# A change to a kernel

A Trainium2 kernel in raw Bass. Each change is traced through the code before it is run; then its result is given, and at the end why.

## The inputs

From the reference program:

~~~python
D_MODEL = 1024
BATCH = 1
SEQ = 512
DEPTH = 1
HEAD_DIM = 128
MIX_WIDTH = D_MODEL
GDN_WIDTH = MIX_WIDTH // 2
RET_WIDTH = MIX_WIDTH - GDN_WIDTH
GDN_HEADS = GDN_WIDTH // HEAD_DIM
RET_HEADS = RET_WIDTH // HEAD_DIM
SHORT_CONV = 4
FFN_CONV = 3
D_FF = ((8 * D_MODEL // 3 + 255) // 256) * 256
CHUNK = 64
RET_ROPE_BASE = 10000.0
EPS = 1e-6
IN_SPLITS = (GDN_WIDTH, GDN_WIDTH, GDN_WIDTH, GDN_WIDTH, GDN_HEADS, GDN_HEADS,
             RET_WIDTH, RET_WIDTH, RET_WIDTH, RET_WIDTH)
IN_COLS = 4 * GDN_WIDTH + 2 * GDN_HEADS + 4 * RET_WIDTH
DEPTH_2 = 2
HEAD_DIM_2 = 64
Q_HEADS = 8
KV_HEADS = 2
GROUP = Q_HEADS // KV_HEADS
ATTN_WIDTH = Q_HEADS * HEAD_DIM_2
KV_WIDTH = KV_HEADS * HEAD_DIM_2
WINDOW = 128
BLOCK = 128
POOL_WIDTH = D_MODEL - ATTN_WIDTH
POOL_WINDOWS = (2, 4, 8, 16)
POOL_GROUPS = len(POOL_WINDOWS)
POOL_GC = POOL_WIDTH // POOL_GROUPS
EVEN_IN = ATTN_WIDTH + 2 * KV_WIDTH + ATTN_WIDTH + POOL_WIDTH + POOL_WIDTH
CONV_WIDTH = D_MODEL
CONV_K = 31
def setup_inputs(seed=0):
    out = dict(first_inputs(seed))
    for name, value in second_inputs(seed + 1).items():
        if name != "x":
            out[name + "_2"] = value
    return out
def setup_inputs(seed=0):
    import zlib
    import numpy as np
    out = dict(_drawn_inputs(seed))
    spreads = {}
    factors = {'gdn_norm_w': 4.504, 'mlp_norm_w': 2.939, 'a_sinks_2': 3.802, 'c_ln_b_2': 4.766}
    for name, (base, spread) in spreads.items():
        noise = np.random.default_rng([zlib.crc32(name.encode()), seed]).standard_normal(out[name].shape)
        drawn = base * np.exp(spread * noise) if base else spread * noise
        out[name] = __import__('jax').numpy.asarray(drawn.astype(out[name].dtype))
    for name, factor in factors.items():
        out[name] = (out[name] * factor).astype(out[name].dtype)
    return out
~~~

## The kernel

This version passes the check below. Parts that the changes do not touch are left out, as marked.

~~~python
import math
from contextlib import ExitStack
import numpy as np
import concourse.bass as bass
from concourse import mybir
P = 128
S = 512
D = 1024
KT = D // P
NB = S // P
H = 4
GW = H * P
# ... lines 13 to 23 left out
CK = 31
# ... lines 25 to 31 left out
VECS = [("attn_norm_w", 8), ("mlp_norm_w", 8), ("final_norm_w", 8), ("pre0", 8), ("pre1", 8),
        ("post0", 8), ("post1", 8), ("pool_scale", 4), ("dw_b", 8), ("ln_g", 8), ("ln_b", 8),
        ("gdn_norm_w", 1)]
VEC_AT, _n = {}, 0
for _name, _rows in VECS:
    VEC_AT[_name] = _n
    _n += _rows
NVEC = _n
U1, U2, U3, U4, U5, U6, U7, U8 = 0, 32, 40, 84, 108, 126, 134, 158
# ... lines 41 to 54 left out
QUADS = (U1, U2, U6, U7)
POOL_SQUARES = 5
# ... lines 57 to 83 left out
def build(nc, a, const, out, x_t):
    ctx = ExitStack()
    with ctx:
# ... lines 87 to 89 left out
        def sem(name):
            return ctx.enter_context(nc.semaphore(name))
        RAW = at("raw", [P, 2, KT, 256], F32, 0)
        WH = at("w_hi", [P, 4, 4, P], F32R, 16384)
        WL = at("w_lo", [P, 4, 4, P], F32R, 24576)
        XA = at("x_a", [P, KT, 2, S], F32R, 32768)
        AR = 65536
        G = 204800
        IDENT = at("ident", [P, P], F32, G)
# ... lines 99 to 101 left out
        VEC = at("vec", [P, NVEC], F32, G + 5120)
        GCW = at("gdn_conv", [P, 4, 12], F32, G + 5120 + 352)
        MCW = at("mlp_conv", [P, 3, 44], F32, G + 5664)
        DCW = at("dw_conv", [P, CK, KT], F32, G + 6208)
# ... lines 106 to 108 left out
        ROWS = at("rows", [P, 6, P], F32, AR)
        V = at("v", [P, H, S], F32, AR + 16384)
        RV = at("ret_v", [P, H, NB, P], F32, AR + 24576)
        XTOK = at("x_tok", [P, NB, D], F32, AR + 32768)
        XT = at("x_t", [P, KT, S], F32, AR + 16384)
# ... lines 114 to 137 left out
        SC = at("scratch", [P, 4, S], F32, AR + 124960)
# ... lines 139 to 203 left out
        REST = at("x_by_token", [P, NB, D], F32, A3)
        YTOK = at("y_by_token", [P, NB, D], F32, A3 + 57344)
        WPOST = at("post_w", [P, D], F32, A3 + 75776)
        PS = ctx.enter_context(nc.psum_tensor("ps", [P, 8, S], F32))
# ... lines 208 to 212 left out
        RLN = LSQ[:, 0, :]
        raw_in = [sem("raw_in0"), sem("raw_in1")]
        w_hi, w_lo = sem("w_hi_ready"), sem("w_lo_ready")
        half_done = sem("half_done")
        bank_free = sem("bank_free")
        op_src, op_hi, op_lo = sem("op_src"), sem("op_hi"), sem("op_lo")
        sq_ready, acc_done = sem("sq_ready"), sem("acc_done")
        sqw_ready, accw_done = sem("weighted_sq_ready"), sem("weighted_acc_done")
        pre0_mean, pre0_rstd = sem("pre0_mean_ready"), sem("pre0_rstd_ready")
# ... lines 222 to 227 stand in the diff
        par_filled, par_ready = sem("par_filled"), sem("par_ready")
        ones_ready = sem("ones_ready")
        conv_ready, silu_done = sem("gdn_conv_ready"), sem("gdn_silu_done")
        ab_split, ab_filled, ab_rows = sem("ab_split"), sem("ab_filled"), sem("ab_rows")
        abt_filled, abt_ready, rcol_ready = sem("abt_filled"), sem("abt_ready"), sem("rcol_ready")
        sp_in, sp_done, gb_ready = sem("softplus_in"), sem("softplus_exp"), sem("g_beta_ready")
        sqk, ssq_filled, r4_ready = sem("kq_squares"), sem("kq_ssq_filled"), sem("kq_norm_ready")
        kq_normed, gu_ready = sem("kq_normed"), sem("gu_ready")
        gc_filled, gc_ready, lb_ready = sem("gc_filled"), sem("gc_ready"), sem("lb_ready")
# ... lines 237 to 280 left out
        def vec(name, k=0):
            c = VEC_AT[name] + k
            return VEC[:, c:c + 1]
        @block.sync
        def _(sp):
            def rows(w, r0, n, c0):
                return w[r0:r0 + n * P, bass.ds(c0, 256)].rearrange("(k p) c -> p k c", p=P)
            def free_slot(p):
                sp.wait_ge(w_lo, split_when_free(p))
            def wide_pair(p, w, r0, c0):
                for k in (0, 2):
                    sp.dma_start(RAW[:, p % 2, 2 * k:2 * k + 4, :].rearrange("p (k t) c -> p k (t c)", t=2),
                                 w[r0 + k * P:r0 + (k + 2) * P, c0:c0 + 512]
                                 .rearrange("(k p) c -> p k c", p=P)).then_inc(raw_in[p % 2], 16)
            def pair(p, slot, w, c0, r0=0, n=8):
                m = n // 2
# ... lines 297 to 326 stand in the diff
            sp.dma_start(ALD[:, 0:4], a["gdn_a_log"][0].rearrange("(a n) -> a n", a=1)
                         .broadcast_to([P, 4])).then_inc(c2_in, 16)
            sp.dma_start(ALD[:, 4:8], a["gdn_dt_bias"][0].rearrange("(a n) -> a n", a=1)
                         .broadcast_to([P, 4])).then_inc(c2_in, 16)
            sp.dma_start(MASK[:, :], const["masks"]).then_inc(c2_in, 16)
            sp.dma_start(CS[:, :, :], const["cos_sin"]).then_inc(c2_in, 16)
            sp.dma_start(DR[:, :, :], const["ret_decay"]).then_inc(c2_in, 16)
            sp.wait_ge(op_src, KT)
            sp.dma_start(x_t, XT[:, :, :]).then_inc(x_kept, 16)
# ... lines 336 to 338 left out
            for p in range(2, 16):
                free_slot(p)
                if wide(2 * p):
                    wide_pair(p, w_in, (p - 6) * 512, starts[6])
                else:
                    pair(p, p % 2, w_in, starts[p])
# ... lines 345 to 356 left out
            with sp.Fori(0, 11) as i:
                for s in range(2):
                    sp.wait_ge(w_lo, i * 8 + 4 * (U3 // 2 + s - 1))
                    pair(0, s, w_up, i * 256 + s * DFF)
            w_down = a["w_down"][0]
            with sp.Fori(0, 2) as i:
                for j in range(6):
                    sp.wait_ge(w_lo, i * 24 + 4 * (U4 // 2 + j - 1))
                    g = j % 3
                    pair(0, j % 2, w_down, i * 512 + 256 * (j // 3), r0=g * D, n=8 if g < 2 else 6)
            w5 = a["a_w_in_2"][0]
            for p in range(U5 // 2, U6 // 2):
# ... lines 369 to 378 left out
                if j == 1:
                    sp.wait_ge(half_done, 2 * U5)
                    sp.dma_start(ALI[:, :, :], const["alibi"]).then_inc(ali_in, 16)
                    sp.dma_start(PW[:, :, :], a["b_pool_w_2"][0].rearrange("g c d -> c g d")) \
                        .then_inc(ali_in, 16)
                    sp.dma_start(ITAB[:, :, :], const["inv_cnt"]).then_inc(ali_in, 16)
# ... lines 385 to 396 left out
            for p in range(U7 // 2, U7 // 2 + 8):
                free_slot(p)
                j = p - U7 // 2
                for ab in range(2):
                    sp.dma_start(RAW[:, p % 2, :, ab * P:(ab + 1) * P],
                                 w7[:, ab * D + j * P:ab * D + (j + 1) * P]
                                 .rearrange("(k p) c -> p k c", p=P)).then_inc(raw_in[p % 2], 16)
                if j == 2:
                    sp.wait_ge(op_src, 40)
                    sp.dma_start(WPOST[:, :], a["post_norm_2"][1:2, :].broadcast_to([P, D])) \
                        .then_inc(wpost_in, 16)
            for p in range(U7 // 2 + 8, U8 // 2):
                free_slot(p)
                pair(p, p % 2, w7, 2 * D + (p - U7 // 2 - 8) * 256)
# ... lines 411 to 444 left out
        def _(gp):
            def split_lo(n, later=0):
                gp.wait_ge(w_hi, later + n + 1)
                nc.gpsimd.tensor_tensor(ring_half(WL, n), raw_half(n), f32(ring_half(WH, n)), SUB) \
                    .then_inc(w_lo, 1)
            def unit(u):
                split_lo(2 * u)
                split_lo(2 * u + 1)
# ... lines 453 to 456 left out
            nc.gpsimd.memset(PAD[:, :, 0:3], 0.0).then_inc(ones_ready, 1)
            def add_squares(st, k0, k1, squares):
                if k0 == 0 and st > 0:
                    gp.wait_ge(rstd_ready, st)
                for k in range(k0, k1):
                    gp.wait_ge(sq_ready, squares_before(st) + k + 1)
                    if k == 0:
                        nc.gpsimd.tensor_copy(ACC[:, :], squares[:, 0, :]).then_inc(acc_done, 1)
                    else:
# ... lines 466 to 477 stand in the diff
            nc.gpsimd.tensor_tensor(LB[:, :, :], LOWER.unsqueeze(1).broadcast_to([P, 16, P]),
                                    BETA.unsqueeze(2).broadcast_to([P, 16, P]), MUL).then_inc(lb_ready, 1)
            unit(14)
            unit(15)
            unit(16)
            gp.wait_ge(dexp, 1)
            nc.gpsimd.tensor_tensor(T[:, :, :], T[:, :, :], UPPER.unsqueeze(1).broadcast_to([P, 16, P]),
                                    MUL).then_inc(dt_ready, 1)
            for u in range(17, U3):
                unit(u)
            with gp.Fori(0, 11) as i:
                for j in range(8):
                    split_lo(2 * U3 + j, i * 8)
            def tap_parts_made():
# ... lines 492 to 496 left out
                nc.gpsimd.tensor_copy(EYE32[:, :], IDENT[:, 0:32]).then_inc(tap_parts, 1)
                for r in range(1, 4):
                    gp.wait_ge(tap_parts, 4 + r)
                    nc.gpsimd.tensor_tensor(EYE32[:, :], EYE32[:, :], IDENT[:, 32 * r:32 * r + 32], ADD) \
                        .then_inc(tap_parts, 1)
                gp.wait_ge(tap_rounded, 1)
                nc.gpsimd.tensor_tensor(DCWL[:, 1:32, :], DCW[:, :, :], f32(DCWH[:, 1:32, :]), SUB) \
                    .then_inc(tap_parts, 1)
                gp.wait_ge(tap_parts, 9)
            def tap_weights(k):
                if k == 1:
                    gp.wait_ge(half_done, 2 * U7)
# ... lines 509 to 519 left out
            for u in range(U4, UNITS):
                split_lo(2 * u)
                split_lo(2 * u + 1)
# ... lines 523 to 532 left out
        def _(act):
# ... lines 534 to 542 left out
            def split_hi(n, i=None):
                p = unit_half(n)[0] // 2
                if n >= UNITS * 2:
                    return
                if i is None:
                    act.wait_ge(raw_in[p % 2], 16 * loads_before(p))
                    if n >= 4:
                        act.wait_ge(half_done, n - 3)
                else:
                    act.wait_ge(raw_in[p % 2], i * 32 + 16 * loads_before(p))
                    act.wait_ge(half_done, i * 8 + n - 3)
                nc.scalar.activation(ring_half(WH, n), raw_half(n), ACT.Copy).then_inc(w_hi, 1)
            def splits(u):
                if u not in QUADS and u - 1 not in QUADS:
                    split_hi(2 * u + 3)
                if u not in QUADS and u + 1 not in QUADS:
                    split_hi(2 * u + 4)
            def operand_hi(src, dst, scale):
                nc.scalar.activation(dst, src, ACT.Copy, scale=scale).then_inc(op_hi, 1)
            def square(st, k, src, dst):
                if k >= 2:
                    act.wait_ge(acc_done, squares_before(st) + k - 1)
                nc.scalar.activation(dst, src, ACT.Square).then_inc(sq_ready, 1)
            def stat(st):
                table(LN_EXP_SET)
                rstd(st)
            def rstd(st):
# ... lines 570 to 584 stand in the diff
                act.wait_ge(conv_ready, u + 1)
                d = KQ[:, u % 4, u // 4, :] if u < 8 else V[:, u - 8, :]
                nc.scalar.activation(d, d, ACT.Silu).then_inc(silu_done, 1)
            def values(c):
                act.wait_ge(tok_filled, 2 * c + 2)
                for h in range(H):
                    nc.scalar.activation(VB[:, h, :], PS[:, 5, h * P:(h + 1) * P], ACT.Copy,
                                         scale=BETA[:, 4 * c + h:4 * c + h + 1]).then_inc(tokv_ready, 1)
            def new_values(c):
# ... lines 594 to 623 left out
            def ret_operand(h):
                act.wait_ge(op_src, 8 + h + 1)
                operand_hi(RV[:, h, :, :].rearrange("p b i -> p (b i)"), XA[:, h, 0, :], 1.0)
            for u in range(U1, U2):
                if u == 15:
                    split_hi(34)
                else:
                    splits(u)
                if u == 0:
                    stat(0)
# ... lines 634 to 654 left out
                if u == 14:
# ... lines 656 to 660 left out
                    split_hi(33)
# ... lines 662 to 699 left out
                if u == 31:
                    weights_t(3)
                    act.wait_ge(half_done, 2 * U2)
# ... lines 703 to 709 left out
                    act.wait_ge(op_src, 12)
# ... lines 711 to 714 left out
            split_hi(2 * U2 + 2)
            split_hi(2 * U2 + 3)
# ... lines 717 to 721 left out
            def head_operand(h):
                act.wait_ge(op_src, 12 + h + 1)
                operand_hi(KQ[:, h, 1, :], XA[:, 4 + h, 0, :], 1.0)
            head_rstd(0)
            head_rstd(1)
            split_hi(2 * U2 + 4)
# ... lines 728 to 731 left out
            split_hi(2 * U2 + 5)
            head_operand(2)
            head_operand(3)
            def from_residual(k):
                act.wait_ge(bank_free, M2 + k + 1)
                operand_hi(RES[:, k, :], XB[:, k, 0, :], vec("mlp_norm_w", k))
# ... lines 738 to 744 left out
            split_hi(2 * U3 + 3)
            stat(1)
# ... lines 747 to 756 left out
            for j in range(4):
                if j > 0:
                    split_hi(2 * (U3 + j) + 3)
                split_hi(2 * (U3 + j) + 4)
                gate_and_product(j, 0)
            with act.Fori(0, 10) as i:
                for j in range(4):
                    split_hi(2 * (U3 + 4 + j) + 3, i)
                    split_hi(2 * (U3 + 4 + j) + 4, i)
                    gate_and_product(j, i * 2 + 2)
            def from_down(k):
                act.wait_ge(bank_free, M4 + k + 1)
                operand_hi(RES[:, k, :], XA[:, k, 0, :], vec("pre0", k))
# ... lines 770 to 772 left out
                nc.scalar.activation(SQW[:, k % 2, :], RES[:, k, :], ACT.Square, scale=vec("final_norm_w", k)) \
# ... lines 774 to 780 left out
            split_hi(2 * U5 + 1)
            from_down(KT - 2)
            split_hi(2 * U5 + 2)
            from_down(KT - 1)
            def final_rstd():
                table(LN_EXP_SET)
                act.wait_ge(stat_filled, 3)
                step(nc.scalar.activation(RFIN[:, :], PS[:, 7, :], ACT.Ln, bias=CB[:, 0:1], scale=1.0 / D))
# ... lines 789 to 801 left out
            for u in range(U5, U6):
# ... lines 803 to 826 left out
                if j == 9:
                    act.wait_ge(py_filled, 1)
                    for g in range(4):
                        nc.scalar.activation(PL[:, g, :], MX[:, g, :], ACT.Copy,
                                             scale=vec("pool_scale", g)).then_inc(py_taken, 1)
                    act.wait_ge(bank_free, M5 + 10)
                    nc.scalar.activation(GA[:, :, :], GA[:, :, :], ACT.Silu).then_inc(gate_done, 1)
                if j == 10:
                    for t in range(4):
                        act.wait_ge(op_src, 24 + t + 1)
# ... lines 837 to 841 left out
            split_hi(2 * U6 + 2)
            split_hi(2 * U6 + 3)
            act.wait_ge(bank_free, M5 + 18)
            nc.scalar.activation(GB[:, 3, :], GB[:, 3, :], ACT.Silu).then_inc(gate_done, 1)
            for g in range(4):
                act.wait_ge(op_src, 28 + g + 1)
                operand_hi(MIXF[:, 4 + g, :], XB[:, 4 + g, 0, :], 1.0)
            split_hi(2 * U6 + 4)
            split_hi(2 * U6 + 5)
            for u in range(U6, U7):
                splits(u)
                k = u - U6
                if k == 1:
                    nc.scalar.activation(DCWH[:, 1:32, :], DCW[:, :, :], ACT.Copy).then_inc(tap_rounded, 1)
# ... lines 856 to 859 left out
            act.wait_ge(half_done, 2 * U7)
            square(4, KT - 1, PS[:, (M6 + KT - 1) % 4, :], SQ3[:, 1, :])
            split_hi(2 * U7 + 2)
            rstd(4)
            split_hi(2 * U7 + 3)
            for k in range(KT):
                if k in (4, 5):
                    split_hi(2 * U7 + k)
                if k == 6:
                    split_hi(2 * U7 + 7)
                act.wait_ge(op_src, 32 + k + 1)
                operand_hi(RES[:, k, :], XA[:, k, 0, :], vec("pre1", k))
                nc.scalar.activation(SQ5[:, k, :], RES[:, k, :], ACT.Square).then_inc(sq_ready, 1)
                if k == 5:
                    split_hi(2 * U7 + 6)
# ... lines 875 to 896 left out
            def ln_tile(k):
                act.wait_ge(ln_in, k + 1)
                nc.scalar.activation(CV[:, k, :], CV[:, k, :], ACT.Silu, bias=vec("ln_b", k)).then_inc(ln_done, 1)
            def ln_operand(k):
                act.wait_ge(op_src, 40 + k + 1)
                operand_hi(CV[:, k, :], XB[:, k, 0, :], 1.0)
            for n in range(24):
                u = U7 + n
                if n >= 3:
                    split_hi(2 * u + 3)
                if n == 3:
                    stat(5)
# ... lines 909 to 914 left out
                if n >= 2:
                    split_hi(2 * u + 4)
# ... lines 917 to 929 left out
            split_hi(2 * U8 + 3)
            for k in range(3, KT + 1):
# ... lines 932 to 936 left out
                split_hi(2 * U8 + k + 1)
# ... lines 938 to 942 left out
            def square_by_token(g, b):
                if b < NB - 1:
                    act.wait_ge(y_done, 3 * g + b + 1)
                else:
                    act.wait_ge(half_done, 2 * U8 + 8 * (g + 1))
# ... lines 948 to 951 left out
            def deviation(b):
                act.wait_ge(yss_ready, b + 1)
                nc.scalar.activation(AS[:, 2, b:b + 1], AS[:, 1, b:b + 1], ACT.Sqrt, bias=CB[:, 0:1],
                                     scale=1.0 / D).then_inc(ysd_ready, 1)
# ... lines 956 to 959 left out
            for k in range(4):
                x_by_token(k)
                if k % 2 == 1:
                    split_hi(2 * U8 + 10 + k // 2)
            for b in range(NB):
                square_by_token(0, b)
            for k in range(4):
                split_hi(2 * U8 + 12 + k)
# ... lines 968 to 977 left out
        def _(dve):
# ... lines 979 to 985 left out
            def tile_done(u):
                dve.wait_ge(half_done, halves_when_done(u))
            def operand_lo(f, src, dst_lo, dst_hi, scale=1.0):
                dve.wait_ge(op_hi, f + 1)
                v.scalar_tensor_tensor(out=dst_lo, in0=src, scalar=scale, in1=f32(dst_hi), op0=MUL, op1=SUB) \
                    .then_inc(op_lo, 1)
            def accumulate(st, k, sq):
                n = squares_before(st) + k
                dve.wait_ge(sq_ready, n + 1)
                if k == 0:
                    v.tensor_copy(ACC[:, :], sq).then_inc(acc_done, 1)
                else:
                    dve.wait_ge(acc_done, n)
                    v.tensor_tensor(ACC[:, :], ACC[:, :], sq, ADD).then_inc(acc_done, 1)
            MX16 = MX.rearrange("p b (h i) -> p (b h) i", h=H)
            def lastdim(ap):
                return ap.unsqueeze(2).broadcast_to([P, 16, P])
# ... lines 1003 to 1027 stand in the diff
                x = PAD[:, u % 2, :]
                v.tensor_tensor(x[:, 3:3 + S], PS[:, u % 4, :], RSTD[:, :], MUL).then_inc(bank_free, 1)
                dve.wait_ge(bank_free, u + 1)
                step(v.tensor_scalar(d, x[:, 3:3 + S], GCW[:, 3, t:t + 1], None, MUL))
                for i in (2, 1):
                    step(v.scalar_tensor_tensor(out=d, in0=x[:, i:i + S], scalar=GCW[:, i, t:t + 1],
                                                in1=d, op0=MUL, op1=ADD))
                v.scalar_tensor_tensor(out=d, in0=x[:, 0:S], scalar=GCW[:, 0, t:t + 1], in1=d,
                                       op0=MUL, op1=ADD).then_inc(conv_ready, 1)
            SWAP = [i ^ 1 for i in range(32)]
            def rotate_tile(u):
# ... lines 1039 to 1043 left out
                v.stream_shuffle(SC[:, u % 2, :], PS[:, u % 4, :], SWAP).then_inc(bank_free, 1)
                dve.wait_ge(bank_free, u + 1)
                step(v.tensor_tensor(SC[:, u % 2, :], SC[:, u % 2, :], CS[:, 1, :], MUL))
                v.tensor_tensor(d, d, SC[:, u % 2, :], ADD).then_inc(rot_ready, 1)
            def level(l):
# ... lines 1049 to 1051 left out
                def part(bank, off):
                    return PS[:, bank, off:off + 256].rearrange("p (h b s) -> p h b s", h=H, s=s)
# ... lines 1054 to 1091 left out
            for u in range(U1, U2):
# ... lines 1093 to 1135 left out
                if u == 16:
# ... lines 1137 to 1143 left out
                    v.scalar_tensor_tensor(out=T[:, :, :], in0=T[:, :, :], scalar=-1.0,
                                           in1=IDENT[:, :].unsqueeze(1).broadcast_to([P, 16, P]),
# ... lines 1146 to 1158 left out
                elif u < 15:
                    pass
                elif u == 15:
# ... lines 1162 to 1170 left out
                elif u < 24:
# ... lines 1172 to 1181 left out
                if u == 30:
                    dve.wait_ge(rr_ready, 2)
                    for h in range(H):
# ... lines 1185 to 1188 left out
                        v.tensor_tensor(o, o, GT[:, h, :], MUL).then_inc(op_src, 1)
            for h in range(H):
                operand_lo(8 + h, RV[:, h, :, :].rearrange("p b i -> p (b i)"), XA[:, h, 1, :], XA[:, h, 0, :])
            for h in range(H + 1):
                if h < H:
                    dve.wait_ge(rr_ready, 2 + h + 1)
                    o = KQ[:, h, 1, :]
                    step(v.scalar_tensor_tensor(out=o, in0=o, scalar=vec("gdn_norm_w"), in1=RR[:, h, :],
# ... lines 1197 to 1199 left out
                    v.tensor_tensor(o, o, GT[:, 4 + h, :], MUL).then_inc(op_src, 1)
                if h >= 1:
                    operand_lo(12 + h - 1, KQ[:, h - 1, 1, :], XA[:, 3 + h, 1, :], XA[:, 3 + h, 0, :])
            def after_residual(k):
                operand_lo(16 + k, RES[:, k, :], XB[:, k, 1, :], XB[:, k, 0, :], vec("mlp_norm_w", k))
                accumulate(1, k, SQ2[:, k % 2, :])
# ... lines 1206 to 1214 left out
            dve.wait_ge(half_done, 2 * U3)
# ... lines 1216 to 1219 left out
            with dve.Fori(0, 11) as i:
                late[0] = i * PER
                for j in range(4):
                    dve.wait_ge(half_done, i * 8 + 2 * (U3 + j + 1))
# ... lines 1224 to 1226 left out
                    w = [MCW[:, q, bass.ds(t, 1)] for q in range(3)]
# ... lines 1228 to 1248 left out
            for k in range(KT):
                tile_done(U4 + 6 * (k // 2) + 4 + k % 2)
                v.tensor_tensor(RES[:, k, :], PS[:, (M4 + k) % 4, :], RES[:, k, :], ADD).then_inc(bank_free, 1)
                operand_lo(24 + k, RES[:, k, :], XA[:, k, 1, :], XA[:, k, 0, :], vec("pre0", k))
                accumulate(2, k, SQ4B[:, k % 2, :])
# ... lines 1254 to 1262 left out
            step(v.scalar_tensor_tensor(out=ACCW[:, :], in0=PS[:, 6, :], scalar=1.0 / D, in1=RFIN[:, :],
# ... lines 1264 to 1267 left out
            for k in range(KT):
                v.scalar_tensor_tensor(out=RES[:, k, :], in0=RES[:, k, :], scalar=vec("final_norm_w", k),
                                       in1=RFIN[:, :], op0=MUL, op1=MUL).then_inc(op_src, 1)
# ... lines 1271 to 1300 left out
            for u in range(U5, U6):
# ... lines 1302 to 1308 left out
                bank = PS[:, (M5 + n) % 4, :]
                dst = (QS[:, n, :] if n < 4 else KS[:, :] if n == 4 else SQ3[:, 0, :] if n == 5 else
                       GA[:, n - 6, :] if n < 10 else UPD[:, 0, 16:] if n < 14 else GB[:, n - 14, :])
                v.tensor_tensor(dst, bank, RSTD[:, :], MUL).then_inc(bank_free, 1)
# ... lines 1313 to 1315 left out
                if n == 16:
                    dve.wait_ge(ov_taken, 8)
                    dve.wait_ge(gate_done, 3)
                    for t in range(4):
                        v.tensor_tensor(MIXF[:, t, :], MIXF[:, t, :], GA[:, t, :], MUL).then_inc(op_src, 1)
                    for t in range(4):
                        operand_lo(32 + t, MIXF[:, t, :], XB[:, t, 1, :], XB[:, t, 0, :])
            dve.wait_ge(py_taken, 4)
            for g in range(5):
                if g < 4:
                    dve.wait_ge(gate_done, 4 + g)
                    v.tensor_tensor(MIXF[:, 4 + g, :], PL[:, g, :], GB[:, g, :], MUL).then_inc(op_src, 1)
                if g >= 1:
                    operand_lo(36 + g - 1, MIXF[:, 3 + g, :], XB[:, 3 + g, 1, :], XB[:, 3 + g, 0, :])
            def post(st, name, f, yt):
                dve.wait_ge(rstd_ready, st + 1)
                first = steps[0]
                def scaled_tile(k):
                    if k >= 2:
                        dve.wait_ge(op_src, 32 + k - 1)
                    v.scalar_tensor_tensor(out=yt[:, k % 2, :], in0=Y[:, k, :], scalar=vec(name, k),
# ... lines 1337 to 1339 left out
                for k in range(KT):
                    dve.wait_ge(dchain, first + k + 1)
                    v.tensor_tensor(RES[:, k, :], RES[:, k, :], yt[:, k % 2, :], ADD).then_inc(op_src, 1)
                    if k < KT - 1:
                        scaled_tile(k + 1)
                    dve.wait_ge(op_src, 32 + k + 1)
                    operand_lo(f + k, RES[:, k, :], XA[:, k, 1, :], XA[:, k, 0, :], vec("pre1", k))
            for k in range(KT):
                if k == KT - 1:
                    accumulate(4, k - 1, SQ3[:, (k - 1) % 2, :])
# ... lines 1350 to 1353 left out
                if 1 <= k < KT - 1:
                    accumulate(4, k - 1, SQ3[:, (k - 1) % 2, :])
            post(4, "post0", 40, YT)
# ... lines 1357 to 1401 left out
            def center(k):
                dve.wait_ge(dchain, steps[0])
                dve.wait_ge(cv_ready, k + 1)
                v.scalar_tensor_tensor(out=CV[:, k, :], in0=CV[:, k, :], scalar=vec("dw_b", k), in1=MEAN,
# ... lines 1406 to 1418 left out
            def ln_statistics():
                dve.wait_ge(lnsum_filled, 2)
                v.tensor_scalar(OFF, PS[:, 7, :], 1.0 / D, None, MUL).then_inc(off_ready, 1)
                dve.wait_ge(off_ready, 1)
                step(v.tensor_tensor(ACC[:, :], OFF, OFF, MUL))
                step(v.scalar_tensor_tensor(out=ACC[:, :], in0=PS[:, 6, :], scalar=1.0 / D, in1=ACC[:, :],
# ... lines 1425 to 1428 left out
            def ln_scaled(k):
                dve.wait_ge(rstd_ready, 7)
                v.scalar_tensor_tensor(out=CV[:, k, :], in0=CV[:, k, :], scalar=vec("ln_g", k),
                                       in1=RLN, op0=MUL, op1=MUL).then_inc(ln_in, 1)
            def ln_gated(k):
                dve.wait_ge(ln_done, k + 1)
                dve.wait_ge(gate_done, 7 + k + 1)
                v.tensor_tensor(CV[:, k, :], CV[:, k, :], GT3[:, k, :], MUL).then_inc(op_src, 1)
            def ln_low(k):
                dve.wait_ge(op_src, 40 + k + 1)
                operand_lo(48 + k, CV[:, k, :], XB[:, k, 1, :], XB[:, k, 0, :])
            for n in range(24):
# ... lines 1441 to 1443 left out
                if n in CONV_AFTER:
                    k = CONV_AFTER[n]
                    add_phases(k)
                    if k == 0:
                        dve.wait_ge(cv_ready, 1)
                        step(v.tensor_scalar(ACC[:, :], CV[:, 0, :], vec("dw_b", 0), None, ADD))
                    elif k == 1:
                        dve.wait_ge(cv_ready, 2)
                        v.scalar_tensor_tensor(out=ACC[:, :], in0=CV[:, 1, :], scalar=vec("dw_b", 1),
                                               in1=ACC[:, :], op0=ADD, op1=ADD).then_inc(shift_sum, 1)
                    elif k == 2:
# ... lines 1455 to 1462 left out
                    else:
# ... lines 1464 to 1466 left out
                        elif k == 4:
# ... lines 1468 to 1504 left out
            for b in range(NB + 1):
# ... lines 1506 to 1509 left out
                if b >= 1:
# ... lines 1511 to 1515 left out
                    y = YTOK[:, c, 512:D]
                    v.scalar_tensor_tensor(out=y, in0=y, scalar=AS[:, 3, c:c + 1], in1=REST[:, c, 512:D],
# ... lines 1518 to 1522 left out
        def _(pe):
            mm, tr = nc.tensor.matmul, nc.tensor.transpose
            def operand(f):
                pe.wait_ge(op_hi, f + 1)
                pe.wait_ge(op_lo, f + 1)
            def three(out, w_hi_, w_lo_, x_hi_, x_lo_, first, last):
                mm(out, w_hi_, x_hi_, start=first, stop=False)
                mm(out, w_hi_, x_lo_, start=False, stop=False)
                return mm(out, w_lo_, x_hi_, start=False, stop=last)
            def half_unit(n, out, X, k0, kn, first, last, fill=None, later=None):
                for s_ in (w_hi, w_lo):
                    pe.wait_ge(s_, n + 1 if later is None else later + (n + 1))
                for k in range(kn):
                    if fill is not None:
                        operand(8 * fill + k0 + k)
                    ins = three(out, WH[:, n % 4, k, :], WL[:, n % 4, k, :],
                                X[:, k0 + k, 0, :], X[:, k0 + k, 1, :],
                                first and k == 0, last and k == kn - 1)
                ins.then_inc(half_done, 1)
# ... lines 1542 to 1548 left out
            def four_halves(m, X, fill, k0):
                for k in range(2):
                    operand(8 * fill + k0 + k)
                    for j in range(4):
                        if k == 0:
                            if k0 == 0:
                                pe.wait_ge(bank_free, m + j - 3)
                            pe.wait_ge(w_hi, 2 * U7 + k0 + j + 1)
                            pe.wait_ge(w_lo, 2 * U7 + k0 + j + 1)
                        three(PS[:, (m + j) % 4, :], WH[:, j, k, :], WL[:, j, k, :],
                              X[:, k0 + k, 0, :], X[:, k0 + k, 1, :], k0 + k == 0, False)
                for j in range(4):
                    if k0 == 4 and j == 3:
                        pre1_stat()
                    for k in range(2, 4):
                        if j == 0:
                            operand(8 * fill + k0 + k)
                        ins = three(PS[:, (m + j) % 4, :], WH[:, j, k, :], WL[:, j, k, :],
                                    X[:, k0 + k, 0, :], X[:, k0 + k, 1, :], False, k0 + k == KT - 1)
                    ins.then_inc(half_done, 1)
            def unit(u, m, X, fill=None, later=None, mlater=None, midway=None):
                for q in QUADS:
                    if 0 <= u - q < 4:
                        if u == U7:
                            four_halves(m, X, fill, 0)
# ... lines 1574 to 1580 stand in the diff
                                half_unit(2 * q + j, PS[:, (m + j) % 4, :], X, 0, 4, True, False,
                                          fill if j == 0 else None)
                                if j == 0 and u == U2:
                                    deltanet_ssq()
                            if midway is not None:
                                stat(midway)
                        half_unit(2 * q + 4 + u - q, PS[:, m % 4, :], X, 4, 4, False, True,
                                  fill if u == q else None)
                        return
                if m >= 4:
                    pe.wait_ge(bank_free, m - 3 if mlater is None else mlater + (m - 3))
                out = PS[:, m % 4, :]
                half_unit(2 * u, out, X, 0, 4, True, False, fill, later)
                half_unit(2 * u + 1, out, X, 4, 4, False, True, fill, later)
            def wide_half(n, X, fill=None, last_of=None):
# ... lines 1596 to 1598 left out
                for s_ in (w_hi, w_lo):
                    pe.wait_ge(s_, n + 1)
                if fill is not None:
                    operand(8 * fill + k)
                w, wl = (r[:, n % 4, :, :].rearrange("p t c -> p (t c)") for r in (WH, WL))
                for b in range(NB):
# ... lines 1605 to 1607 left out
                    ins = three(PS[:, (m + b) % 4, :], xh, xl, w, wl, k == 0, k == KT - 1)
                    if k == KT - 1 and b < NB - 1 and last_of is not None:
                        ins.then_inc(last_of, 1)
                ins.then_inc(half_done, 1)
            def stat(st):
                pe.wait_ge(acc_done, squares_before(st) + 8)
                mm(PS[:, 7, :], ONES[:, :], ACC[:, :], start=True, stop=True).then_inc(stat_filled, 1)
# ... lines 1615 to 1622 left out
            def final_stats():
                stat(2)
# ... lines 1625 to 1628 left out
                for b in range(NB):
                    ins = mm(PS[:, 6, b:b + 1], RSTD[0:1, b * P:(b + 1) * P], ONES[0:1, 0:1],
                             start=True, stop=True)
                return ins
            def x_tile(k):
                if k >= 4:
                    pe.wait_ge(op_src, k - 3)
                for b in range(NB):
                    ins = tr(PS[:, 4 + k % 4, b * P:(b + 1) * P], XTOK[:, b, k * P:(k + 1) * P], IDENT[:, :])
# ... lines 1638 to 1657 stand in the diff
                if h == 0 or h == 2:
                    pe.wait_ge(rot_ready, 3 if h == 0 else 7)
                if h == 1 or h == 3:
                    pe.wait_ge(rot_ready, 4 if h == 1 else 8)
                def score(jb):
                    if 4 * h + jb >= 2:
                        pe.wait_ge(rs_ready, 4 * h + jb - 1)
                    mm(PS[:, 4 + jb % 2, 0:S - jb * P], RK[:, h % 2, jb * P:(jb + 1) * P],
                       RQ[:, h % 2, jb * P:], start=True, stop=True).then_inc(rs_filled, 1)
# ... lines 1667 to 1677 left out
            def level(l):
# ... lines 1679 to 1681 left out
                if l > 0:
                    for c in range(NB):
                        pe.wait_ge(upd_done, 4 * (l - 1) + c + 1)
                        for h in range(H):
                            ins = tr(PS[:, 4 + c, h * P:(h + 1) * P], TT[:, 4 * c + h, :], IDENT[:, :])
# ... lines 1687 to 1705 left out
            def by_token(c):
# ... lines 1707 to 1709 left out
                for j, bank in ((0, 4), (1, 5)):
                    for h in range(H):
                        src = KQ[:, h, 0, c * P:(c + 1) * P] if j == 0 else V[:, h, c * P:(c + 1) * P]
                        ins = tr(PS[:, bank, h * P:(h + 1) * P], src, IDENT[:, :])
# ... lines 1714 to 1757 left out
            for u in range(U1, U2):
                if 12 <= u < 16:
                    wide_half(2 * u, XA)
                    wide_half(2 * u + 1, XA)
                else:
                    unit(u, u, XA, fill=0 if u == 0 else None, midway=0)
                if u == 3:
                    pe.wait_ge(ab_split, 2)
                    pe.wait_ge(rstd_ready, 1)
                    for k in range(KT):
                        ins = three(PS[0:8, 7, :], ABH[:, k, :], ABL[:, k, :], XA[:, k, 0, :], XA[:, k, 1, :],
                                    k == 0, k == KT - 1)
                    ins.then_inc(ab_filled, 1)
                if u == 4:
                    pe.wait_ge(ab_rows, 1)
                    rstd_columns(1)
                    for c in range(NB):
                        ins = tr(PS[:, 7, 8 * c:8 * c + 8], AB[:, c * P:(c + 1) * P], IDENT[0:8, 0:8])
# ... lines 1776 to 1806 left out
                if u == 17:
                    pe.wait_ge(qkt_ready, 1)
                    pe.wait_ge(t2_ready, 1)
                    for a_ in range(16):
                        ins = tr(PS[:, 4 + a_ // 4, (a_ % 4) * P:(a_ % 4 + 1) * P], T[:, a_, :], IDENT[:, :])
# ... lines 1812 to 1849 left out
            for k in range(KT):
                unit(U2 + k, M2 + k, XA, fill=1 if k == 0 else None)
            unit(U3, M3, XB, fill=2)
            pe.wait_ge(rr_ready, 2 + H)
            stat(1)
# ... lines 1855 to 1861 left out
            with pe.Fori(0, 2) as i:
                for j in range(12):
# ... lines 1864 to 1871 left out
                    for hf in range(2):
                        half_unit(2 * (U4 + j) + hf, PS[:, m % 4, :], ACTS, 8 * g + kn * hf, kn,
                                  g == 0 and hf == 0, g == 2 and hf == 1, later=i * 24)
            def probs_t(j):
# ... lines 1876 to 1880 left out
                for t in range(4):
                    for w in range(1 if j < 2 else 0, 2):
                        ins = tr(PS[:, 6 + t // 2, (2 * (t % 2) + w) * P:(2 * (t % 2) + w + 1) * P],
                                 SB[:, j % 2, t, w * P:(w + 1) * P], IDENT[:, :])
# ... lines 1885 to 1904 left out
            for u in range(U5, U6):
                n = u - U5
                unit(u, M5 + n, XA, fill=3 if n == 0 else None)
# ... lines 1908 to 1910 left out
                if j == 0:
                    pe.wait_ge(bank_free, M5 + 6)
                    pe.wait_ge(rstd_ready, 4)
                    for b in range(NB):
                        ins = tr(PS[:, 7, b * P:(b + 1) * P], SQ3[:, 0, b * P:(b + 1) * P], IDENT[:, :])
# ... lines 1916 to 1963 left out
            for n in range(24):
                unit(U7 + n, m7(n), XA, fill=5 if n == 0 else None)
# ... lines 1966 to 1971 left out
            def x_by_token(k):
                if k >= 4:
                    pe.wait_ge(rest_taken, k - 3)
                for b in range(NB):
                    ins = tr(PS[:, REST_BANK[k % 4], b * P:(b + 1) * P], RES[:, k, b * P:(b + 1) * P],
                             IDENT[:, :])
# ... lines 1978 to 1989 left out
def constants():
# ... lines 1991 to 2008 left out
    return {
        "ident": np.eye(P, dtype=f),
# ... lines 2011 to 2016 left out
_INS = ["x", "attn_norm_w", "w_in", "gdn_conv_w", "gdn_a_log", "gdn_dt_bias", "gdn_norm_w", "w_out",
        "mlp_norm_w", "w_up", "mlp_conv_w", "w_down", "final_norm_w", "pre_norm_2", "post_norm_2",
        "a_w_in_2", "a_sinks_2", "b_pool_w_2", "b_pool_scale_2", "ab_w_out_2", "c_w_in_2", "c_dw_w_2",
        "c_dw_b_2", "c_ln_g_2", "c_ln_b_2", "c_w_out_2"]
def kernel(**inputs):
# ... lines 2022 to 2024 left out
    arrays, a, const = {}, {}, {}
# ... lines 2026 to 2029 left out
    for name, x in constants().items():
        arrays["const_" + name] = x
        const[name] = nc.dram_tensor("const_" + name, x.shape, F32, kind="ExternalInput").ap()
    out = nc.dram_tensor("result", (1, S, D), F32, kind="ExternalOutput").ap()
    x_t = nc.dram_tensor("x_by_feature", (P, KT, S), F32, kind="Internal").ap()
    build(nc, a, const, out, x_t)
    r = run(nc, [arrays], core_ids=[0])
    return r.results[0]["result"]
~~~

## The check

Each version is built for the chip and then run in the instruction-level simulator with its race detector on. The run must end, and the outputs must be finite and agree with the reference within bounds. A version can fail by a data race, a semaphore race, a deadlock, NaN or inf, wrong values, a read of memory that it has not written, or a refusal by the build. The simulator fills memory that was never written with NaN and refuses most reads of bytes that still belong to an earlier tile.

## Change 1, to the kernel above

~~~diff
--- before.py
+++ after.py
@@ -222,6 +222,7 @@
         stat_filled, rstd_ready = sem("stat_filled"), sem("rstd_ready")
         dchain, achain, gchain = sem("dve_step"), sem("act_step"), sem("pool_step")
         x_in, c_in, out_done = sem("x_in"), sem("const_in"), sem("out_done")
+        x_rest_in, vec_in, vec_filled = sem("x_rest_in"), sem("vec_in"), sem("vec_filled")
         c2_in, x2_in, ali_in = sem("const2_in"), sem("x2_in"), sem("alibi_in")
         x_kept, ident_in = sem("x_kept"), sem("ident_in")
         xt_filled = sem("xt_filled")
@@ -297,30 +298,12 @@
                 for k0, kn in ((0, m), (m, n - m)):
                     sp.dma_start(RAW[:, slot, k0:k0 + kn, :], rows(w, r0 + k0 * P, kn, c0)) \
                         .then_inc(raw_in[slot], 16)
+            w_in = a["w_in"][0]
             for b in range(NB):
-                sp.dma_start(XTOK[:, b, :], a["x"][0, b * P:(b + 1) * P, :]).then_inc(x_in, 16)
-            sp.dma_start(IDENT[:, :], const["ident"]).then_inc(ident_in, 16)
-            r = 0
-            srcs = {"pre0": a["pre_norm_2"][0], "pre1": a["pre_norm_2"][1],
-                    "post0": a["post_norm_2"][0], "post1": a["post_norm_2"][1],
-                    "attn_norm_w": a["attn_norm_w"][0], "mlp_norm_w": a["mlp_norm_w"][0],
-                    "final_norm_w": a["final_norm_w"], "pool_scale": a["b_pool_scale_2"][0],
-                    "dw_b": a["c_dw_b_2"][0], "ln_g": a["c_ln_g_2"][0], "ln_b": a["c_ln_b_2"][0],
-                    "gdn_norm_w": a["gdn_norm_w"][0]}
-            for name, n in VECS:
-                sp.dma_start(ROWS[r:r + n, 0, :], srcs[name].rearrange("(k p) -> k p", p=P)) \
-                    .then_inc(c_in, 16)
-                r += n
-            w_in = a["w_in"][0]
-            sp.dma_start(ROWS[0:48, 1, :], a["gdn_conv_w"][0].rearrange("i (t p) -> (i t) p", p=P)) \
-                .then_inc(c_in, 16)
-            mc = a["mlp_conv_w"][0].rearrange("i (t p) -> (i t) p", p=P)
-            dc = a["c_dw_w_2"][0, :, 0, :].rearrange("i (t p) -> (i t) p", p=P)
-            sp.dma_start(ROWS[0:66, 2, :], mc[0:66, :]).then_inc(c_in, 16)
-            sp.dma_start(ROWS[0:66, 5, :], mc[66:132, :]).then_inc(c_in, 16)
-            sp.dma_start(ROWS[0:124, 3, :], dc[0:124, :]).then_inc(c_in, 16)
-            sp.dma_start(ROWS[0:124, 4, :], dc[124:248, :]).then_inc(c_in, 16)
+                sp.dma_start(XTOK[:, b, 0:512], a["x"][0, b * P:(b + 1) * P, 0:512]).then_inc(x_in, 16)
             pair(0, 0, w_in, 512)
+            for b in range(NB):
+                sp.dma_start(XTOK[:, b, 512:D], a["x"][0, b * P:(b + 1) * P, 512:D]).then_inc(x_rest_in, 16)
             pair(1, 1, w_in, 768)
             sp.dma_start(ABR[:, :, :], w_in[:, 4 * GW:4 * GW + 8].rearrange("(k p) c -> p k c", p=P)) \
                 .then_inc(c2_in, 16)
@@ -466,12 +449,14 @@
                         gp.wait_ge(acc_done, squares_before(st) + k)
                         nc.gpsimd.tensor_tensor(ACC[:, :], ACC[:, :], squares[:, k % 2, :], ADD) \
                             .then_inc(acc_done, 1)
+            split_lo(0)
+            split_lo(1)
             add_squares(0, 0, 2, SC[:, 2:4, :])
-            split_lo(0)
+            split_lo(2)
             add_squares(0, 2, 4, SC[:, 2:4, :])
-            split_lo(1)
+            split_lo(3)
             add_squares(0, 4, POOL_SQUARES, SC[:, 2:4, :])
-            for u in range(1, 14):
+            for u in range(2, 14):
                 unit(u)
             gp.wait_ge(gb_ready, 1)
             gp.wait_ge(c2_in, 96)
@@ -570,15 +555,37 @@
                 act.wait_ge(stat_filled, st + 1)
                 step(nc.scalar.activation(RSTD[:, :], PS[:, 7, :], ACT.Ln, bias=CB[:, 0:1], scale=1.0 / D))
                 nc.scalar.activation(RSTD[:, :], RSTD[:, :], ACT.Exp, scale=-0.5).then_inc(rstd_ready, 1)
+            nc.scalar.dma_start(IDENT[:, :], const["ident"]).then_inc(ident_in, 16)
+            r = 0
+            srcs = {"pre0": a["pre_norm_2"][0], "pre1": a["pre_norm_2"][1],
+                    "post0": a["post_norm_2"][0], "post1": a["post_norm_2"][1],
+                    "attn_norm_w": a["attn_norm_w"][0], "mlp_norm_w": a["mlp_norm_w"][0],
+                    "final_norm_w": a["final_norm_w"], "pool_scale": a["b_pool_scale_2"][0],
+                    "dw_b": a["c_dw_b_2"][0], "ln_g": a["c_ln_g_2"][0], "ln_b": a["c_ln_b_2"][0],
+                    "gdn_norm_w": a["gdn_norm_w"][0]}
+            for name, n in VECS:
+                nc.scalar.dma_start(ROWS[r:r + n, 0, :], srcs[name].rearrange("(k p) -> k p", p=P)) \
+                    .then_inc(vec_in, 16)
+                r += n
+            nc.scalar.dma_start(ROWS[0:48, 1, :], a["gdn_conv_w"][0].rearrange("i (t p) -> (i t) p", p=P)) \
+                .then_inc(c_in, 16)
+            mc = a["mlp_conv_w"][0].rearrange("i (t p) -> (i t) p", p=P)
+            dc = a["c_dw_w_2"][0, :, 0, :].rearrange("i (t p) -> (i t) p", p=P)
+            nc.scalar.dma_start(ROWS[0:66, 2, :], mc[0:66, :]).then_inc(c_in, 16)
+            nc.scalar.dma_start(ROWS[0:66, 5, :], mc[66:132, :]).then_inc(c_in, 16)
+            nc.scalar.dma_start(ROWS[0:124, 3, :], dc[0:124, :]).then_inc(c_in, 16)
+            nc.scalar.dma_start(ROWS[0:124, 4, :], dc[124:248, :]).then_inc(c_in, 16)
             table(EXP_SET)
             act.wait_ge(par_ready, 1)
             act.wait_ge(ones_ready, 5)
             for k in range(KT):
                 act.wait_ge(op_src, k + 1)
                 operand_hi(XT[:, k, :], XA[:, k, 0, :], vec("attn_norm_w", k))
+                if k == 0:
+                    split_hi(0)
                 square(0, k, XT[:, k, :], SC[:, 2 + k % 2, :])
-                if k % 2 == 1:
-                    split_hi(k // 2)
+                if k in (0, 2, 4):
+                    split_hi(k // 2 + 1)
             split_hi(4)
             split_hi(5)
             def tile_silu(u):
@@ -1003,25 +1010,34 @@
             def x_tile(k):
                 dve.wait_ge(xt_filled, k + 1)
                 v.tensor_copy(XT[:, k, :], PS[:, 4 + k % 4, :]).then_inc(op_src, 1)
-            for k in range(4):
+            x_tile(0)
+            x_tile(1)
+            dve.wait_ge(vec_filled, 1)
+            v.tensor_copy(VEC[:, :], PS[:, 3, 0:NVEC]).then_inc(par_ready, 1)
+            dve.wait_ge(par_ready, 1)
+            x_tile(2)
+            def low(k):
+                dve.wait_ge(op_src, k + 1)
+                operand_lo(k, XT[:, k, :], XA[:, k, 1, :], XA[:, k, 0, :], vec("attn_norm_w", k))
+            low(0)
+            x_tile(3)
+            low(1)
+            low(2)
+            dve.wait_ge(par_filled, 1)
+            v.tensor_copy(GCW[:, :, :].rearrange("p a b -> p (a b)"), PS[:, 3, NVEC:NVEC + 48]) \
+                .then_inc(par_ready, 1)
+            v.tensor_copy(MCW[:, :, :].rearrange("p a b -> p (a b)"), PS[:, 3, NVEC + 48:NVEC + 180]) \
+                .then_inc(par_ready, 1)
+            low(3)
+            v.tensor_copy(DCW[:, :, :].rearrange("p a b -> p (a b)"), PS[:, 2, 0:248]).then_inc(par_ready, 1)
+            for k in range(4, KT):
                 x_tile(k)
-            dve.wait_ge(par_filled, 1)
-            v.tensor_copy(VEC[:, :], PS[:, 0, 0:NVEC]).then_inc(par_ready, 1)
-            v.tensor_copy(GCW[:, :, :].rearrange("p a b -> p (a b)"), PS[:, 0, NVEC:NVEC + 48]) \
-                .then_inc(par_ready, 1)
-            v.tensor_copy(MCW[:, :, :].rearrange("p a b -> p (a b)"), PS[:, 0, NVEC + 48:NVEC + 180]) \
-                .then_inc(par_ready, 1)
-            v.tensor_copy(DCW[:, :, :].rearrange("p a b -> p (a b)"), PS[:, 1, 0:248]).then_inc(par_ready, 1)
+                low(k)
+                if k >= POOL_SQUARES:
+                    accumulate(0, k, SC[:, 2 + k % 2, :])
             dve.wait_ge(par_ready, 4)
             fw, p0 = (VEC[:, VEC_AT[n]:VEC_AT[n] + KT] for n in ("final_norm_w", "pre0"))
             v.tensor_tensor(p0, p0, fw, MUL)
-            for k in range(KT):
-                if k < 4:
-                    x_tile(k + 4)
-                dve.wait_ge(op_src, k + 1)
-                operand_lo(k, XT[:, k, :], XA[:, k, 1, :], XA[:, k, 0, :], vec("attn_norm_w", k))
-                if k >= POOL_SQUARES:
-                    accumulate(0, k, SC[:, 2 + k % 2, :])
             def conv_tile(u):
                 t = {0: 4, 1: 0, 2: 8}[u // 4] + u % 4
                 d = KQ[:, u % 4, u // 4, :] if u < 8 else V[:, u - 8, :]
@@ -1574,7 +1590,10 @@
                             four_halves(m, X, fill, 4)
                         if q == U7:
                             return
-                        if u == q:
+                        if u == U1:
+                            input_quad()
+                            stat(midway)
+                        elif u == q:
                             for j in range(4):
                                 if m >= 4:
                                     pe.wait_ge(bank_free, m + j - 3)
@@ -1638,20 +1657,43 @@
                 ins.then_inc(xt_filled, 1)
             pe.wait_ge(x_in, 16 * NB)
             pe.wait_ge(ident_in, 16)
-            for k in range(4):
-                x_tile(k)
-            pe.wait_ge(c_in, 16 * 17)
             pe.wait_ge(ones_ready, 5)
-            c = 0
-            for slot, n, bank in ((0, NVEC, 0), (1, 48, 0), (2, 66, 0), (5, 66, 0), (3, 124, 1), (4, 124, 1)):
+            x_tile(0)
+            x_tile(1)
+            pe.wait_ge(vec_in, 16 * 12)
+            tr(PS[:, 3, 0:NVEC], ROWS[0:NVEC, 0, :], IDENT[0:NVEC, 0:NVEC]).then_inc(vec_filled, 1)
+            x_tile(2)
+            x_tile(3)
+            pe.wait_ge(c_in, 16 * 5)
+            c = NVEC
+            for slot, n, bank in ((1, 48, 3), (2, 66, 3), (5, 66, 3), (3, 124, 2), (4, 124, 2)):
                 if slot == 3:
                     c = 0
                 ins = tr(PS[:, bank, c:c + n], ROWS[0:n, slot, :], IDENT[0:n, 0:n])
                 c += n
             ins.then_inc(par_filled, 1)
-            for k in range(4, KT):
-                x_tile(k)
-            pe.wait_ge(par_ready, 4)
+            def input_quad():
+                for j in range(2):
+                    pe.wait_ge(w_hi, j + 1)
+                    pe.wait_ge(w_lo, j + 1)
+                for k in range(4):
+                    operand(k)
+                    for j in range(2):
+                        ins = three(PS[:, j, :], WH[:, j, k, :], WL[:, j, k, :],
+                                    XA[:, k, 0, :], XA[:, k, 1, :], k == 0, False)
+                        if k == 3:
+                            ins.then_inc(half_done, 1)
+                    if k == 1:
+                        pe.wait_ge(x_rest_in, 16 * NB)
+                        x_tile(4)
+                        x_tile(5)
+                    if k == 2:
+                        x_tile(6)
+                    if k == 3:
+                        x_tile(7)
+                pe.wait_ge(par_ready, 4)
+                for j in range(2, 4):
+                    half_unit(j, PS[:, j, :], XA, 0, 4, True, False)
             def ret_head(h):
                 if h >= 1:
                     pe.wait_ge(ro_ready, h)
~~~

### Trace

1. The diff, in order.
 - Semaphores: `x_rest_in`, `vec_in`, `vec_filled` are added.
 - SP: `XTOK` loads split into columns 0:512 (`x_in`) and 512:1024 (`x_rest_in`), with `pair(0, ...)` between. The IDENT and ROWS loads leave this queue.
 - GpSimd: `split_lo(0..3)` are moved around `add_squares`; the unit loop now starts at 2.
 - ACT: issues IDENT (`ident_in`), 12 vector loads (`vec_in`) and 5 tap loads (`c_in`). `split_hi(0..3)` now follow k = 0, 0, 2, 4.
 - DVE: VEC, GCW, MCW now come from bank 3, DCW from bank 2, interleaved with `x_tile` and `low`. The `p0` product moves to the end.
 - PE `unit`: `u == U1` calls `input_quad()` and `stat(midway)`.
 - PE start: VEC transpose after two tiles, the remaining tap transposes after four, tiles 4 to 7 inside `input_quad`.

2. Do the split x loads cover the reads? `x_tile(k)` reads `XTOK[:, b, k * P:(k + 1) * P]`. Tiles 0 to 3 read columns 0 to 511, behind `pe.wait_ge(x_in, 16 * NB)`, four increments of 16. Tiles 4 to 7 follow `pe.wait_ge(x_rest_in, 16 * NB)`, again four DMAs. Each wait asks for the full total, so completion order does not matter.

3. The ROWS loads. VECS has 12 names, so `vec_in` ends at 192 = `16 * 12`. `c_in` receives rows slots 1, 2, 5, 3, 4: five DMAs, 80 = `16 * 5`. Each slot is written before its transpose reads it. IDENT is covered by `ident_in`. Plain fp32 copies from the ACT queue are legal HWDGE transfers.

4. Can ACT and GpSimd lock?
 - ACT k=0: hi 0, split 0, square 0, split 1. k=1: square 1. k=2: square 2 needs `acc_done` 1.
 - GpSimd does split_lo(0), (1), needing `w_hi` 1 and 2, both given at k=0. It then adds squares 0 and 1, so `acc_done` is 2.
 - ACT k=2 then gives `w_hi` 3; k=3 needs `acc_done` 2.
 - GpSimd does split_lo(2), then squares 2 and 3, so `acc_done` is 4. ACT k=4 needs 3 and then gives `w_hi` 4. GpSimd does split_lo(3) and square 4: `acc_done` 5.
 - ACT k=5 needs 4, k=6 needs 5, k=7 needs 6. DVE's `accumulate` for 5, 6, 7 supplies 6, 7, 8. The chain advances.

5. Can PE and DVE lock? PE issues tiles 0, 1, VEC, 2, 3 and the taps before any matmul. DVE consumes 0, 1, VEC, 2, low 0, 3, low 1, low 2, then waits `par_filled`, which PE gives before `input_quad`. Matmul k=1 needs `op_lo` 2; tiles 4 and 5 follow with `op_src` at least 1 and 2. Matmul k=3 needs low(3), which DVE does before `x_tile(4)`. Tiles 6 and 7 come after k=2 and k=3; DVE takes them in order. Nothing here waits on itself.

6. Ring and half counts. In `input_quad`, `half_done` rises at k == 3 for j=0, then j=1, then from `half_unit(2)` and `(3)`. `split_hi(4)` needs `half_done` 1 and overwrites ring slot 0; all four k of half 0 are done there, since the Trainium skill's TensorE page says matmuls complete in program order. Halves 2 and 3 need `w_hi`, `w_lo` up to 4, supplied in step 4. For u = 1..3 both branches are skipped, and only `half_unit(2 * q + 4 + u - q, ...)` runs.

7. Bank 7: `stat(0)` writes it after `acc_done` 8. DVE's accumulate 7 comes after its `x_tile(7)` copy, so tile 7 has been read. Banks 4 to 6 are reused behind `op_src`.

8. Banks 2 and 3 against the matmuls: `pe.wait_ge(par_ready, 4)` stands before `half_unit(j, PS[:, j, :], ...)` for j = 2, 3. The four par copies raise `par_ready` in DVE order, so the matmuls do not overtake them. Banks 0 and 1 hold only the products.

9. Bank 3 between the VEC copy and the later transposes. PE writes `tr(PS[:, 3, 0:NVEC], ...)` with `vec_filled`. NVEC is 8·7 + 4 + 8·3 + 1 = 85. DVE then runs `v.tensor_copy(VEC[:, :], PS[:, 3, 0:NVEC]).then_inc(par_ready, 1)`. What holds PE off bank 3 until that read ends?
 - PE goes on with `x_tile(2)` and `x_tile(3)`; the wait in `x_tile` applies only to `k >= 4`.
 - Next is `pe.wait_ge(c_in, 16 * 5)`, raised only by DMAs.
 - Then `tr(PS[:, bank, c:c + n], ...)` with bank 3, columns 85:133, 133:199, 199:265, on all 128 partitions.
 - No wait on `par_ready` or `op_src` stands between. The first `par_ready` wait on PE is in `input_quad`, later.
 So a TensorE write and a VectorE read touch bank 3, the same quadrants, and nothing orders them.

10. Do the disjoint columns save it? Columns 0:85 are not overwritten, so no byte overlaps. The Trainium skill's PSUM page says that a TensorE write with a VectorE read on one bank and quadrant collides even at disjoint columns, and that the rule is to guard by bank and quadrant. Before the change all transposes ended with `par_filled` and only then did DVE read; that single handover has been split. Overlap in time is not certain: eight fp32 transposes stand between the two, while DVE may have two tile copies in front of VEC. The ordering itself is absent on every schedule.

11. Remaining places. The GCW, MCW and DCW copies follow `par_filled`. ACT reads VEC behind `par_ready` 1, and so does DVE through its own wait. `p0` writes only pre0 columns, after `par_ready` 4, while the attn_norm columns are read elsewhere. SC slots are reused behind `acc_done`. Whether `x_in` or `c_in` is awaited elsewhere is in left-out lines.

12. Forecast. Semaphore counts, deadlock and coverage close. The one fault found is the unordered bank 3 pair of step 9: the VEC read by DVE against the tap transposes by PE. With a detector that counts a PSUM bank as the unit, this is reported as a race at start-up. A pass remains possible if only overlapping bytes or actual simultaneous access count.

Verdict before the run: it fails with a data race (chance of passing: 40 in 100).

### Result

The version failed with a data race.

~~~text
PsumBankConflict: PSUM bank conflict (core 0): PE WRITE(ps) and the earlier DVE READ(ps) both use PSUM bank 3, partitions 0-31, and nothing orders them: the earlier instruction is DVE instruction #3 and engine PE is only synchronized with DVE instructions through #0.
Prior Instruction I-2644 : DVE TensorCopy wait:S[vec_filled]>=1 out=[dt.float32@vec_57_set:[[85, 128], [1, 85]]] in=[dt.float32@ps_set+1536:[[4096, 128], [1, 85]]]  update:S[par_ready]++1
Current Instruction I-4422 :  PE Matmult wait:S[const_in]>=80 out=[dt.float32@ps_set+1621:[[4096, 128], [1, 48]]] in=[dt.float32@ident_53_set:[[128, 48], [1, 48]], dt.float32@rows_64_set+128:[[768, 48], [1, 128]]] start_tensor_calc=True stop_tensor_calc=True is_transpose=True tile_size=(64, 128) tile_position=(0, 0) 
~~~

## Why change 1 failed

Another version passed the same check. Against the failing version:

~~~diff
--- before.py
+++ after.py
@@ -1665,6 +1665,7 @@
             x_tile(2)
             x_tile(3)
             pe.wait_ge(c_in, 16 * 5)
+            pe.wait_ge(par_ready, 1)
             c = NVEC
             for slot, n, bank in ((1, 48, 3), (2, 66, 3), (5, 66, 3), (3, 124, 2), (4, 124, 2)):
                 if slot == 3:
~~~

The rule is stated by the message and by the Trainium skill's PSUM page: two engines' accesses to one PSUM bank and quadrant must be ordered, even at disjoint columns.

The change splits one handover in two. DVE runs `v.tensor_copy(VEC[:, :], PS[:, 3, 0:NVEC])` after `vec_filled`. PE meanwhile goes through `x_tile(2)`, `x_tile(3)` and `pe.wait_ge(c_in, 16 * 5)`, which only DMAs raise, then transposes ROWS slot 1 into the same bank. The message gives both: I-2644 reads from 1536 = 3·512, 85 columns; I-4422 writes from 1621 = 1536 + 85, 48 columns. No byte overlaps, but the bank is shared and PE is synchronized with DVE only through #0.

Before the change PE made all six transposes, and DVE waited `par_filled` before any of the four parameter copies; the PE's `pe.wait_ge(par_ready, 4)` guarded the banks afterwards.

The repair, `pe.wait_ge(par_ready, 1)` ahead of the loop, is a real cure. The VEC copy raises `par_ready` first, and the next increments wait for `par_filled`, so the value 1 means that copy is done.

A run on the chip can go wrong: the PSUM page reports `PSUM_COLLISION` for TensorE writes against VectorE reads, disjoint columns included. It needs overlap in time, which is not run here.

The trace in hindsight. Step 9 decided it: it named the VEC read in bank 3 and the tap transposes, and showed that only `c_in` stood before them. The message names exactly that pair, first at columns 85:133.



Step 10 left the overlap in time uncertain, and step 12 left open whether the detector goes by bank. The result settles the second: it goes by bank and quadrant, whatever the columns. Real overlap on a chip stays not run. Step 11's remark on other waits for `x_in` or `c_in` rested on left-out lines and was not needed. No second fault was named.

To carry over. When one batch of transposes into a PSUM bank is split so that another engine reads the first part early, check that the writer waits for that read before its next write to the bank, even at other columns.
